# A change to a kernel

A Trainium2 kernel in raw Bass. Each change is traced through the code before it is run; then its result is given, and at the end why.

## The inputs

From the reference program:

~~~python
D_MODEL = 1024
BATCH = 1
SEQ = 256
DEPTH = 2
N_A = DEPTH // 2
N_B = DEPTH - N_A
HEAD_DIM = 64
MIX_WIDTH = D_MODEL
MEM_HEADS = 4
MEM_WIDTH = MEM_HEADS * HEAD_DIM
MEM_LEN = 256
CONV_CH = MIX_WIDTH - MEM_WIDTH
CONV_K = 3
NSA_HEADS = CONV_CH // HEAD_DIM
NSA_KV_GROUPS = 2
NSA_HPG = NSA_HEADS // NSA_KV_GROUPS
N_BRANCH = 3
NSA_Q_WIDTH = NSA_HEADS * HEAD_DIM
NSA_GATE_WIDTH = NSA_HEADS * N_BRANCH
CMP_LEN = 32
CMP_STRIDE = 16
CMP_HIDDEN = 256
SEL_BLOCK = 64
SEL_TOPK = 16
N_LOCAL_SEL = 2
WINDOW = 512
Q_BLOCK = 128
REL_BUCKETS = 32
REL_MAX_DIST = 1024
FF_DIM = 4 * D_MODEL
EPS = 1e-6
NEG = -1e30
FORCE_SCORE = 1e4
DEPTH_2 = 1
CHUNK = 64
NORM_EPS = 1e-6
RWKV_HEAD = 64
RWKV_WIDTH = D_MODEL
RWKV_HEADS = RWKV_WIDTH // RWKV_HEAD
DECAY_LORA = 64
AAA_LORA = 64
GATE_LORA = 128
RWKV_GN_EPS = 64e-5
RWKV_SPLITS = (RWKV_WIDTH, 2 * RWKV_WIDTH, 3 * RWKV_WIDTH, 3 * RWKV_WIDTH + DECAY_LORA, 3 * RWKV_WIDTH + DECAY_LORA + AAA_LORA)
SSD_WIDTH = 2 * D_MODEL
def setup_inputs(seed=0):
    out = dict(first_inputs(seed))
    for name, value in second_inputs(seed + 1).items():
        if name != "x":
            out[name + "_2"] = value
    return out
def setup_inputs(seed=0):
    import zlib
    import numpy as np
    out = dict(_drawn_inputs(seed))
    spreads = {}
    factors = {'b_q_gain': 5.214,
     'k_gain': 3.906,
     'mem_norm': 4.303,
     'mem_q_gain': 8.0,
     'mem_k_gain': 4.683,
     'b_gate_2': 3.558,
     'rwkv_w_decay_2': 4.713,
     'rwkv_k_k_2': 8.729,
     'rwkv_ln_g_2': 5.847,
     'rwkv_ln_b_2': 8.0,
     'ssd_norm_g_2': 3.428,
     'b_router_group_2': 38.469,
     'b_router_expert_2': 42.945,
     'cmp_pos': 2.811,
     'rwkv_r_k_2': 4.353,
     'ffn_norm_g_2': 4.361}
    for name, (base, spread) in spreads.items():
        noise = np.random.default_rng([zlib.crc32(name.encode()), seed]).standard_normal(out[name].shape)
        drawn = base * np.exp(spread * noise) if base else spread * noise
        out[name] = jnp.asarray(drawn.astype(out[name].dtype))
    for name, factor in factors.items():
        out[name] = (out[name] * factor).astype(out[name].dtype)
    return out
~~~

## The kernel

This version passes the check below. Parts that the changes do not touch are left out, as marked.

~~~python
from contextlib import ExitStack, contextmanager
import numpy as np
import concourse.bass as bass
from concourse import mybir
F32 = mybir.dt.float32
F32R = mybir.dt.float32r
BF16 = mybir.dt.bfloat16
I32 = mybir.dt.int32
ALU = mybir.AluOpType
ACT = mybir.ActivationFunctionType
AX = mybir.AxisListType
P = 128
S = 256
# ... lines 14 to 16 left out
HD = 64
# ... lines 18 to 29 left out
NC = S // CMP_S - 1
# ... lines 31 to 36 left out
CH = S // CT
R_COLS = 3 * RW + 2 * LORA + P
SW = 2048
SH = SW // HD
SG = 4
# ... lines 42 to 46 left out
RING = 4
SLOTS = 64
FAR = 1024.0
UC = 512
# ... lines 51 to 114 left out
        _, kc, cols = self.src[n]
# ... lines 116 to 121 left out
        before = [u for u in range(n - RING, -1, -RING) if self.src[u] is not None][:1]
        assert not before or before[0] < end
        if before and before[0] in self.done:
# ... lines 125 to 127 left out
    def prefetch(self, sp, end, ahead=0):
# ... lines 129 to 132 left out
def program(nc, a, out, at, dumps=()):
    with ExitStack() as ctx:
# ... lines 135 to 157 left out
        ps = ctx.enter_context(nc.psum_tensor("ps", [P, 8, 512], F32))
# ... lines 159 to 163 left out
        def c_(name):
            lo, hi = at[name]
            return const[:, lo:hi]
        ident = c_("ident")
# ... lines 168 to 173 left out
                    def _(sp):
                        sp.dma_start(dd, t[tuple(slice(None) for _ in t.shape)]).then_inc(ds, 16)
                        sp.wait_ge(ds, 16)
# ... lines 177 to 188 left out
        def mlp_units(layer):
            v = []
            for j in range(FF // UC):
                v.append(kxn(a["w_up"][layer], 0, D, j * UC, UC))
                v.append(kxn(a["w_down"][layer], j * UC, UC, 0, D))
# ... lines 194 to 221 left out
        for e in range(NE):
# ... lines 223 to 228 stand in the diff
            loaded = sem(name + "_loaded")
            n_banks = 8
            bank = lambda j: ps[:, j % n_banks]
            nth = [sum(on_vector(i) == on_vector(j) for i in range(j + 1)) for j in range(n_jobs)]
            with meeting() as block:
                @block.tensor
                def _(pe):
                    for j in range(n_jobs):
                        if j >= n_banks:
                            b = j - n_banks
                            pe.wait_ge(free_v if on_vector(b) else free_a, nth[b])
                        produce(pe, j, bank(j)).then_inc(full, 1)
                    for u, j in dict(uses).items():
                        stream.done[u] = (full, j + 1)
                @block.vector
                def _(dve):
                    chain = Chain(dve, chain_v)
                    for j in range(n_jobs):
                        if on_vector(j):
                            dve.wait_ge(full, j + 1)
                            consume(dve, j, bank(j), chain, True).then_inc(free_v, 1)
                @block.scalar
                def _(act):
                    chain = Chain(act, chain_a)
                    for j in range(n_jobs):
                        if not on_vector(j):
                            act.wait_ge(full, j + 1)
                            consume(act, j, bank(j), chain, False).then_inc(free_a, 1)
                @block.sync
                def _(sp):
                    for dst, src in loads:
                        sp.dma_start(dst, src).then_inc(loaded, 16)
                    if uses:
                        stream.prefetch(sp, max(dict(uses)) + 1, ahead)
# ... lines 263 to 269 stand in the diff
            followed, next_hi = sem(name + "_followed"), sem(name + "_next_hi")
            half_chunks = KD // 2
            n_banks = 8
            bank = lambda j: ps[:, j % n_banks]
            nth = lambda j: sum(on_vector(i) == on_vector(j) for i in range(j + 1))
            n_pieces = 2 * len(units)
            groups = sorted({first + h * half_chunks for _, first, _ in units for h in range(2)})
            whole = [], []
            n_full = n_used = 0
            for _, _, products in units:
# ... lines 280 to 283 left out
                n_full += len(done)
                n_used += not done
                whole[1].append((full, n_full) if done else (used, n_used))
            with ExitStack() as on:
# ... lines 288 to 292 left out
                def piece(n):
                    u = units[n // 2][0]
# ... lines 295 to 302 left out
                def programme(split_w, split_h, empty, later=None, split_next=None):
# ... lines 304 to 311 left out
                    for n in range(len(units)):
# ... lines 313 to 315 left out
                        if early and n == len(units) - 1:
# ... lines 317 to 325 left out
                with meeting() as block:
                    if on_pool:
                        @block.gpsimd
                        def _(pool):
# ... lines 330 to 335 stand in the diff
                                for step, (job, kind, c0, width, t, first, last) in \
                                        [(s, p) for s in steps(2 * n + half) for p in products]:
# ... lines 338 to 342 left out
                                    if half == 0 and first and job >= n_banks:
                                        b = job - n_banks
                                        pe.wait_ge(free_v if on_vector(b) else free_a, nth(b))
# ... lines 346 to 357 left out
                                    if last and half == 1:
# ... lines 359 to 364 stand in the diff
                        def split_w(n, s):
                            u = units[n // 2][0]
# ... lines 367 to 374 left out
                        def empty(j):
                            if not on_vector(j):
                                act.wait_ge(full, j + 1)
                                consume(act, j, bank(j), chain, False).then_inc(free_a, 1)
                            if act_then:
                                act.wait_ge(free_v, nth(j))
                                act_then(act, j).then_inc(followed, 1)
                        def split_next():
                            w, raw, u = early
# ... lines 384 to 388 left out
                    def _(dve):
# ... lines 390 to 400 left out
                        def empty(j):
                            if on_vector(j):
                                dve.wait_ge(full, j + 1)
                                consume(dve, j, bank(j), chain, True).then_inc(free_v, 1)
                        def later(j):
                            dve.wait_ge(followed, j + 1)
                            dve_then(dve, j, chain)
                        def split_next():
                            w, raw, u = early
# ... lines 410 to 412 left out
                        programme(split_w, split_h, empty, later if dve_then else None, split_next)
                    @block.sync
                    def _(sp):
                        for dst, source in loads:
                            sp.dma_start(dst, source).then_inc(loaded, 16)
                        for n, (u, _, _) in enumerate(units):
                            stream.done[u] = (w_lo, 2 * (n + 1) + 2)
                        stream.prefetch(sp, units[-1][0] + 1, ahead)
                        if loads:
                            sp.wait_ge(loaded, 16 * len(loads))
# ... lines 423 to 474 left out
        for name, _, n in gain_rows:
# ... lines 476 to 479 left out
        def gain(name, i=0, n=HD):
            lo = g_at[name][0] + i
            return gains[:, lo:lo + n]
# ... lines 483 to 491 left out
        def opening(mem, rows, table, hb, kn, kv, sq, st):
# ... lines 493 to 506 left out
            on_pool = [r for r in row_list if r[0]]
            x_banks = [4, 5, 6, 7, 0, 1, 2, 3]
            keys = lambda l: kv[:, l, :, 0:MW]
            with meeting() as block:
# ... lines 511 to 642 left out
                def _(pe):
# ... lines 644 to 665 left out
                    pe.wait_ge(rows_landed, 16 * len(on_pool))
# ... lines 667 to 669 left out
                    pe.matmul(ps[0:NH, 6, :], table[0:NBK + 1, :], c_("hot")[0:NBK + 1, :],
# ... lines 671 to 691 left out
        def norm(name, src, outs, scaled=None, sync=None):
            with ExitStack() as on:
# ... lines 694 to 701 left out
                with meeting() as block:
# ... lines 703 to 718 left out
                    def _(dve):
# ... lines 720 to 726 left out
                        for c in range(KD):
# ... lines 728 to 731 left out
                            for n, (gname, g0, (hi, lo)) in enumerate(in_parts):
                                dve.wait_ge(led, c * len(in_parts) + n + 1)
                                dve.scalar_tensor_tensor(lo[:, c, :], ps[:, c, 0:S], col(gname, g0 + c),
# ... lines 735 to 740 stand in the diff
                            pe.transpose(ps[:, c, 0:P], scaled[:, 0, c * P:(c + 1) * P], ident)
                        pe.wait_ge(scaled_a, 1)
                        for c in range(KD):
                            pe.transpose(ps[:, c, P:S], scaled[:, 1, c * P:(c + 1) * P], ident).then_inc(turned, 1)
                    @block.gpsimd
                    def _(pool):
                        pool.wait_ge(squares, NT)
                        pool.tensor_scalar(stat[:, 0, :], stat[:, 0, :], EPS, None, ALU.add).then_inc(squares, 1)
                        pool.wait_ge(squares, NT + 1)
                        pool.tensor_tensor(stat[:, 1, :], stat[:, 0, :], c_("minus_half")[:, 0:NT], ALU.pow)\
                            .then_inc(rooted, 1)
                    @block.sync
# ... lines 753 to 761 stand in the diff
                        act.activation(sq, src, ACT.Square, scale=HD ** -0.5 / k).then_inc(sums, 1)
                    for n, (dst, src, sq, st, g, k) in enumerate(items):
                        act.wait_ge(means, 2 * n + 2)
                        act.activation(st[:, 1], st[:, 0], ACT.Sqrt).then_inc(roots, 1)
                @block.vector
                def _(dve):
                    for n, (dst, src, sq, st, g, k) in enumerate(items):
# ... lines 769 to 772 left out
                    for dst, src in copies:
                        dve.tensor_copy(dst, src)
                    at = 0
                    for n, (dst, src, sq, st, g, k) in enumerate(items):
# ... lines 777 to 788 left out
        def attention(name, items, cat, cT=None):
            n = len(items)
# ... lines 791 to 794 left out
            for i, it in enumerate(items):
# ... lines 796 to 798 left out
            small = any(it["kind"] == "c" for it in items)
            deep = 3
            with ExitStack() as on:
# ... lines 802 to 815 left out
                def segments(buf, i):
                    it = items[i]
                    return buf[:, i % deep, 0:2 * it["per"]]
                def packed(i):
                    it = items[i]
                    return probs[:, i % deep, 0:2 * it["per"] * it["keys"]]
                with meeting() as block:
                    @block.tensor
                    def _(pe):
                        def scores(i):
                            it = items[i]
                            if i >= 2:
                                if items[i - 2]["kind"] == "mem":
# ... lines 829 to 834 left out
                        def turn(i):
                            it = items[i]
# ... lines 837 to 847 left out
                        def values(i):
                            it = items[i]
# ... lines 850 to 856 left out
                                p_t = cT[:, it["t"], b * P:(b + 1) * P] if where == "c" else pT[:, i % 2, b * P:(b + 1) * P]
                                mm = pe.matmul(dst, v, p_t, start=begin, stop=end)
# ... lines 859 to 867 stand in the diff
                                values(i - 1)
                    @block.vector
                    def _(dve):
                        chain = Chain(dve, chain_sem)
                        def maxima(i):
                            it = items[i]
# ... lines 874 to 904 left out
                        def scale(i):
                            it = items[i]
# ... lines 907 to 922 left out
                        def take(i):
                            it = items[i]
# ... lines 925 to 988 left out
        def add_projection(name, u0, src, early=None):
# ... lines 990 to 1010 left out
                def _(pe):
                    for c in range(chunks):
                        if c >= 8:
                            pe.wait_ge(left, c - 7)
                        for t in range(NT):
                            mm = pe.transpose(ps[:, c % 8, t * P:(t + 1) * P], src[:, t, c * P:(c + 1) * P], ident)
                        mm.then_inc(turned, 1)
                @block.scalar
                def _(act):
                    for c in range(chunks):
                        act.wait_ge(turned, c + 1)
                        act.activation(pair[0][:, c, :], ps[:, c % 8, 0:S], ACT.Copy, scale=scale(c) if scale else 1.0)\
                            .then_inc(led, 1)
                @block.vector
                def _(dve):
                    for c in range(chunks):
                        dve.wait_ge(led, c + 1)
                        dve.scalar_tensor_tensor(pair[1][:, c, :], ps[:, c % 8, 0:S], scale(c) if scale else 1.0,
                                                 pair[0][:, c, :].bitcast(F32), ALU.mult, ALU.subtract)\
                            .then_inc(left, 1)
        def close_sums(pe, closed=None):
            nought = c_("noughts").bitcast(BF16)
# ... lines 1033 to 1037 left out
        def mlp(layer, h_both, w_first):
# ... lines 1039 to 1047 left out
            ups, rest, rect, squared, hid_hi, hid_lo, downs, closed, w_hi, w_lo = \
                (sem(f"mlp{layer}_{s}") for s in ("ups", "rest", "summed", "squared", "hid_hi", "hid_lo", "downs",
# ... lines 1050 to 1052 left out
            with ExitStack() as on:
# ... lines 1054 to 1068 left out
                with meeting() as block:
                    @block.tensor
                    def _(pe):
                        nought = c_("noughts").bitcast(BF16)
# ... lines 1073 to 1107 left out
                    def _(act):
# ... lines 1109 to 1131 left out
                        act.activation(begun[:, 0:1], c_("noughts")[0:1, 0:1], ACT.Copy).then_inc(w_hi, 2)
# ... lines 1133 to 1140 left out
                    def _(dve):
# ... lines 1142 to 1161 left out
                        dve.tensor_copy(begun[:, 1:2], c_("noughts")[0:1, 0:1]).then_inc(w_lo, 2)
# ... lines 1163 to 1175 left out
                    def _(sp):
                        stream.prefetch(sp, u0)
                        with sp.Fori(0, trips - 1) as i:
                            for n in range(RING):
                                sp.wait_ge(w_lo, i * (body * pieces) + 2 * (n + 1))
                                sp.dma_start(stream.view(u0 + n), (up_v, down_v)[n % 2][i + 1, n // 2])\
                                    .then_inc(stream.sems[n], 16)
                        for n in range(RING):
                            stream.done[u0 + n_units - RING + n] = (w_lo, (trips - 1) * body * pieces + 2 * (n + 1))
                        stream.issued = u0 + n_units
                        stream.prefetch(sp, u0 + n_units)
        def conv_layer(kn, first):
            with ExitStack() as on:
# ... lines 1189 to 1203 left out
                units = [(u0 + n, 0, products[4 * n:4 * n + 4]) for n in range(5)]
# ... lines 1205 to 1213 left out
                def query_norm(dve, t, chain):
# ... lines 1215 to 1218 left out
                    g = gain("mem_q_gain").unsqueeze(1).broadcast_to(shape)
# ... lines 1220 to 1232 left out
                def query_roots(pool, taken, nth):
                    for t in range(NT):
                        pool.wait_ge(taken, nth(q_job + t))
                        pool.tensor_scalar(st[:, 0, t], st[:, 0, t], 1.0, EPS * HD, ALU.mult, ALU.add)\
                            .then_inc(q_added, 1)
                        pool.wait_ge(q_added, t + 1)
# ... lines 1239 to 1245 stand in the diff
                        src = (qn[:, t], kn[:, 1, t])[of]
# ... lines 1247 to 1252 left out
                early = mlp_first(0, first)
                add_projection("out0", unit["out0"], cat, early)
                return early[0]
        def memory_queries(layer, q, qT):
            with ExitStack() as on:
                qn = sb("mq_n", [P, NT, MW], on=on)
# ... lines 1259 to 1265 stand in the diff
            return dict(
                kind="mem", t=t, per=2, keys=M, factors=[], taker="scalar",
                scores=[(a_, k * M, M, qT[rows(a_), k, t * P:(t + 1) * P], mem_kT[rows(a_), layer, k, :])
                        for k in range(2) for a_ in range(2)],
                values=[(chunk0 + k, a_, mem_v[:, layer, kt, (2 * k + a_) * HD:(2 * k + a_ + 1) * HD],
# ... lines 1271 to 1278 left out
        def shared_kv(sh, hkv):
            with ExitStack() as on2:
# ... lines 1281 to 1303 left out
                    return copy(eng, vector, kv[:, t, second * 2 * P:(second + 1) * 2 * P], bank[:, 0:2 * P])
                stage("kv", 2 + 2 * NT, produce, consume, on_vector=lambda j: j < 2 or j % 2 == 0,
# ... lines 1306 to 1311 stand in the diff
                            for g in range(G):
                                for part in range(2):
                                    src = pair[:, i, g, part * CMP_S:part * CMP_S + NC * CMP_S]\
                                        .rearrange("p (c l two) -> p l c two", c=NC, two=2)[:, :, :, 0]
                                    pos = col("cmp_pos", i * CMP_L // 2 + part * half, half)
                                    dve.tensor_tensor(flat[:, i, part * half:(part + 1) * half, g * NC:(g + 1) * NC],
                                                      src, pos.unsqueeze(2).broadcast_to([P, half, NC]), ALU.add)
# ... lines 1319 to 1326 left out
                stage("cmp1", 2, mlp1, lambda eng, j, bank, chain, vector:
                      eng.activation(hidden[:, j, :], bank[0:G * NC, 0:CMP_H], ACT.Gelu_apprx_tanh),
                      on_vector=lambda j: False, uses={u1: 0, u1 + 1: 1})
# ... lines 1330 to 1355 left out
                stage("cmp2", 2, mlp2, take2, on_vector=lambda j: True)
                sq = sb("kn_sq", [P, 3, NT, G, HD], on=on2)
                st = sb("kn_st", [P, 3, 2, NT, G], on=on2)
                items = [([cdup[:, :, w].unsqueeze(1) for w in range(2)], kc[:, :, :, :], sq[0:NC, 2, 0:1],
                          st[0:NC, 2, :, 0:1], gain("k_gain", 0)[0:NC, :], 1.0)]
                for b in range(2):
                    src = heads(kv[:, :, 2 * b * P:(2 * b + 1) * P])
                    items.append(([dup[:, b, :, :, w] for w in range(2)], src, sq[:, b], st[:, b],
                                  gain("k_gain", (1 + b) * HD), 1.0))
                head_norm("kn", items, copies=[(sh["v"][b][:, :, :], kv[:, :, (2 * n + 1) * P:(2 * n + 2) * P])
# ... lines 1366 to 1384 left out
        def nsa_layer(sh, first):
            with ExitStack() as on:
# ... lines 1387 to 1426 left out
                items = []
# ... lines 1428 to 1466 left out
                early = mlp_first(1, first)
                add_projection("out1", unit["out1"], cat, early)
                return early[0]
        def rwkv(by_a):
            with ExitStack() as on:
# ... lines 1472 to 1477 left out
                with ExitStack() as on2:
# ... lines 1479 to 1488 left out
                    split_stage("rwkv_in", feature_products(u0, n_ch), consume, hT, on_vector=lambda j: True,
# ... lines 1490 to 1508 left out
                with meeting() as block:
                    @block.tensor
                    def _(pe):
                        for n in range(CH):
                            for c in range(RC):
                                for hp in range(2):
                                    mm = pe.matmul(ps[rows(hp), n, c * CT:(c + 1) * CT], y_of[rows(hp), n, c, :],
                                                   c_("ident64")[rows(hp), :], start=True, stop=True)
                            mm.then_inc(turned, 1)
                    @block.scalar
                    def _(act):
                        for n in range(CH):
                            act.wait_ge(turned, n + 1)
                            act.activation(pair[0][:, :, n * CT:(n + 1) * CT],
                                           ps[:, n].rearrange("p (c s) -> p c s", c=RC), ACT.Copy).then_inc(led, 1)
                    @block.vector
                    def _(dve):
                        for n in range(CH):
                            dve.wait_ge(led, n + 1)
                            part = slice(n * CT, (n + 1) * CT)
                            dve.tensor_tensor(pair[1][:, :, part], ps[:, n].rearrange("p (c s) -> p c s", c=RC),
                                              pair[0][:, :, part].bitcast(F32), ALU.subtract)
                project("up_rwkv", unit["up_rwkv"], None, by_a, pair=pair)
        def rwkv_prepare(on, lora, r, k, v, w_da, w_g, qr, bh, kh, kk, carry, bonus, gate):
# ... lines 1533 to 1548 left out
            ident64 = c_("ident64")
# ... lines 1550 to 1552 left out
            units = lambda z, h: z[:, h * half * CH:(h + 1) * half * CH, :]
            wide = lambda v, n: v.unsqueeze(2).broadcast_to([P, n, S])
            chunks = lambda z, h: part(z, h).rearrange("p c (n s) -> p (c n) s", n=CH)
# ... lines 1556 to 1569 stand in the diff
                            mm = pe.matmul(ps[:, 4, t * RH + 2 * c:t * RH + 2 * c + 2], tmp[:, c, t * P:(t + 1) * P],
                                           c_("headsel"), start=True, stop=True)
                    mm.then_inc(lengths, 1)
                    pe.wait_ge(up_out, 2 * RC)
                    for n in range(CH):
                        for c in range(RC):
                            for hp in range(2):
# ... lines 1577 to 1582 stand in the diff
                            for t in range(NT):
                                lo = (c % 2) * S + t * P
# ... lines 1585 to 1602 left out
                def _(act):
# ... lines 1604 to 1618 left out
                    for h in range(2):
                        s_ = units(sums, h)
                        q_, r_ = units(qr, h)[:, :, 0:CT], units(qr, h)[:, :, CT:]
# ... lines 1622 to 1637 left out
                def _(dve):
# ... lines 1639 to 1642 left out
                    for c in range(RC):
                        dve.wait_ge(up_out, 2 * c + 1)
                        last = dve.tensor_tensor_scan(sums[:, c * CH:(c + 1) * CH, :].rearrange("p n s -> p (n s)"),
                                                      c_("restart"), dec[:, c, :], 0.0, ALU.mult, ALU.add)
# ... lines 1647 to 1681 left out
                def _(pool):
                    chain = Chain(pool, chain_p)
                    chain(pool.tensor_scalar(keep[:, :], col("k_a", 0, RC), -1.0, 1.0, ALU.mult, ALU.add))
                    for c in range(RC):
                        pool.wait_ge(up_out, 2 * c + 2)
                        last = pool.tensor_scalar(kh[:, c, :], aa[:, c, :], col("k_a", c), keep[:, c:c + 1],
                                                  ALU.mult, ALU.add)
                    last.then_inc(khat, 1)
        def rwkv_chunks(on, v, r, k, gate, bonus, qr, bh, kh, kk, carry):
# ... lines 1691 to 1792 left out
                def _(pe):
                    for n, (g, p, s) in enumerate(order):
                        if s >= 0:
                            pe.wait_ge(taken, n - 1)
                            products(pe, g, p, s).then_inc(made, 1)
# ... lines 1798 to 1856 left out
            with meeting() as block:
                @block.tensor
                def _(pe):
                    for n in range(CH):
                        for s in range(3):
                            for p in range(2):
                                if s == 2:
                                    pe.wait_ge(seq_taken, at_step[(n, 1, p)])
                                if (n, s, p) in at_step:
                                    if before(n, s, p):
                                        pe.wait_ge(seq_taken, before(n, s, p))
                                    sequence(pe, n, s, p).then_inc(seq_made, 1)
                        for p in range(2):
# ... lines 1870 to 1875 stand in the diff
                    wide = lambda z: z.unsqueeze(2).broadcast_to([P, RC, HD])
                    def step(n, s, p):
# ... lines 1878 to 1933 left out
        def ssd(keep):
            HG = SH // SG
            GW = SW // SG
            with ExitStack() as on:
# ... lines 1938 to 1941 left out
                with ExitStack() as on2:
                    dts = sb("ssd_dt", [SH, 6, S], on=on2)
                    xT = sb("ssd_xT", [P, SW // P, S], on=on2)
                    nx, nb = SW // P, 2 * SG
                    n_raw = 3
                    raws = sb("ssd_raw", [P, n_raw, S], on=on2)
                    part = lambda j: xT[:, j, :] if j < nx else bc[:, j - nx, :]
                    chunk_bank = lambda j: ps[:, (j // 2) % 6, (j % 2) * S:(j % 2 + 1) * S]
                    full, raw_out, tapped, tap_chain, opened, x_turned, xs_out = \
                        (sem("xbc_" + s) for s in ("full", "raw_out", "tapped", "tap_chain", "opened", "x_turned", "xs_out"))
# ... lines 1952 to 1962 left out
                    with meeting() as block:
                        @block.tensor
                        def _(pe):
# ... lines 1966 to 1980 left out
                            def turn_x(i4):
                                pe.wait_ge(opened, 4 * i4 + 4)
                                for t in range(NT):
                                    if i4:
                                        pe.wait_ge(xs_out, 2 * i4 + t - 1)
# ... lines 1986 to 1991 left out
                            for n in range(6):
                                unit_products(n)
                                if 1 <= n <= nx // 4:
                                    turn_x(n - 1)
                            pe.wait_ge(dt_made, 1)
                            pe.wait_ge(xs_out, nx // 2 - 1)
                            for i, src in enumerate((z_, u_)):
                                for t in range(NT):
# ... lines 2000 to 2005 stand in the diff
                                if n < 2:
# ... lines 2007 to 2016 left out
                            def first_tap(j):
# ... lines 2018 to 2020 left out
                                act.activation(part(j), chunk_bank(j), ACT.Identity, bias=col("ssd_conv_b", j),
                                               scale=col("ssd_conv_w", 3 * (nx + nb) + j))
# ... lines 2023 to 2027 left out
                            def take_x(i4):
                                for t in range(NT):
                                    act.wait_ge(x_turned, 2 * i4 + t + 1)
                                    act.activation(xs[:, t, i4 * 512:(i4 + 1) * 512], ps[:, 6 + t], ACT.Copy)\
                                        .then_inc(xs_out, 1)
# ... lines 2033 to 2039 left out
                            for n in range(6):
# ... lines 2041 to 2047 left out
                                if 2 <= n <= nx // 4 + 1:
# ... lines 2049 to 2113 left out
                        def _(sp):
                            stream.done[ud] = (dt_full, 1)
                            for n in range(6):
                                stream.done[u0 + n] = (w_lo, 2 * (n + 1) + 1)
                            stream.prefetch(sp, u0 + 3)
                            sp.wait_ge(dt_made, 1)
                            sp.dma_start(acs_row, u_).then_inc(row_out, 16)
                            stream.prefetch(sp, u0 + 6)
                            sp.wait_ge(row_out, 16)
# ... lines 2123 to 2145 left out
                incl = c_("strict_incl")[:, P:]
                per_head = lambda z: z.rearrange("p (h d) -> p h d", d=HD)
                wide = lambda z: z.unsqueeze(2).broadcast_to([P, HG, HD])
                with meeting() as block:
                    @block.sync
                    def _(sp):
                        for q in range(2 * SG):
                            if q >= 2:
                                sp.wait_ge(segs, (q - 1) * HH)
                            sp.dma_start(acs[:, q % 2, :, :], bass.AP(acs_row.tensor, q * HH * S, [[0, P], [1, HH * S]])
                                         .rearrange("p (h s) -> p h s", h=HH)).then_inc((rows_in, rows_in2)[q % 2], 16)
                        for g in range(SG):
                            stream.done[uz + g] = (z_made, NT * (g + 1))
                        stream.prefetch(sp, uz + SG)
                    @block.tensor
                    def _(pe):
# ... lines 2162 to 2172 left out
                        for g in range(SG):
# ... lines 2174 to 2179 stand in the diff
                            if g >= 2:
# ... lines 2181 to 2248 left out
                    def _(pool):
                        for g in range(SG):
                            pool.wait_ge(means, g + 1)
                            pool.tensor_tensor(st[:, 1, g], st[:, 0, g], c_("minus_half")[:, 0:NT], ALU.pow)\
                                .then_inc(roots, 1)
                    @block.vector
                    def _(dve):
# ... lines 2256 to 2272 left out
                        def weigh(h):
# ... lines 2274 to 2315 left out
                        for h in range(SH):
# ... lines 2317 to 2321 left out
                            weigh(h)
# ... lines 2323 to 2341 left out
        def project(name, u0, src, dst, parts=1, pair=None, depth=3, loads=()):
            units = [(u0 + half * parts + r, r * KD, [(half * NT + t, "token", 0, UC, t, r == 0, r == parts - 1)
                                                      for t in range(NT)])
                     for half in range(2) for r in range(parts)]
            split_stage(name, units, lambda eng, j, bank, chain, vector:
                        copy(eng, vector, dst[:, j % NT, (j // NT) * UC:(j // NT + 1) * UC], bank),
                        src, pair=pair, depth=depth, loads=loads)
        def merge(by_a, by_b, bias, gates):
            with ExitStack() as on:
# ... lines 2351 to 2353 left out
                def weigh(dve, j, chain):
# ... lines 2355 to 2359 left out
                        dve.tensor_tensor(part(by_a), part(by_a), src, ALU.add)
                split_stage("gate", token_products(ug, 4), lambda eng, j, bank, chain, vector:
# ... lines 2362 to 2368 stand in the diff
                add_projection("out2", unit["out2"], mT)
        NR = NG + NE
# ... lines 2371 to 2380 left out
        def router(flag, scaled, h_tok, rank, wr, gate_parts, eye, rows, stored):
            with ExitStack() as on:
# ... lines 2383 to 2405 left out
                before = c_("strict_incl")[:, 0:P]
                with meeting() as block:
                    @block.tensor
                    def _(pe):
# ... lines 2410 to 2412 left out
                        nought = c_("noughts").bitcast(BF16)
                        for b in range(4, 8):
                            pe.matmul(ps[:, b], nought[:, 0:P], nought[:, 0:UC], start=True, stop=False)
                        pe.wait_ge(feature_out, 1)
# ... lines 2417 to 2422 stand in the diff
                        pe.matmul(ps[:, 2, NE:2 * NE], before, flat(mask, 1), start=False, stop=True)\
# ... lines 2424 to 2429 left out
                        pe.matmul(ps[0:1, 0, S:S + 1], c_("ones")[:, 0:1], late_any[:, :], start=True,
# ... lines 2431 to 2445 left out
                    def _(dve):
# ... lines 2447 to 2464 left out
                        first_max(gsel[:, :, :], gl, s1[:, 0, :], c_("desc4"), shape4, None, s1[:, 1, :])
# ... lines 2466 to 2479 left out
                        first_max(one[:, 0], pr[:, :, :], s1[:, 0, :], c_("desc8"), shape8, None, s1[:, 1, :])
                        chain(dve.tensor_scalar(t8[:, :, :], one[:, 0], -2.0, None, ALU.mult))
                        chain(dve.tensor_tensor(left[:, :, :], pr[:, :, :], t8[:, :, :], ALU.add))
                        first_max(one[:, 1], left[:, :, :], s1[:, 2, :], c_("desc8"), shape8, None, s1[:, 1, :])
# ... lines 2484 to 2528 left out
                    def _(sp):
                        sp.wait_ge(taken, 1)
                        sp.dma_start(gate_row, rows[:, :]).then_inc(stored, 16)
# ... lines 2532 to 2540 left out
        def experts_stage(h_tok, rank_col, more, landed_more, gate_parts, eye, rows_stored, final_row, final_landed):
# ... lines 2542 to 2547 left out
            with ExitStack() as on:
# ... lines 2549 to 2579 left out
                with meeting() as block:
# ... lines 2581 to 2641 left out
                    def _(act):
# ... lines 2643 to 2650 left out
                        act.activation(y_hi[:, :], c_("noughts"), ACT.Copy).then_inc(y_out, 1)
# ... lines 2652 to 2657 left out
                    def _(dve):
# ... lines 2659 to 2692 left out
                        dve.tensor_copy(y_lo[:, :], c_("noughts")).then_inc(y_rest, 1)
                        dve.tensor_copy(spread[:, 1, :], c_("noughts")[:, 0:S]).then_inc(spread_ready, 1)
# ... lines 2695 to 2707 left out
                    def _(sp):
                        stream.prefetch(sp, u0)
                        sp.dma_start(final_row[:, :], everywhere(a["final_norm_g_2"], D)).then_inc(final_landed, 16)
                        sp.wait_ge(rows_stored, 16)
                        for n in range(n_slots, 3 * NE):
                            e, kind = divmod(n - n_slots, 3)
                            sp.wait_ge(lowered if kind == 2 else grown, e + 1)
                            sp.dma_start(slot(n), stream.src[u0 + n][0]).then_inc(landed(n), 16)
# ... lines 2716 to 2771 left out
                    def _(act):
                        with act.If(any_late(act)):
                            with act.Fori(0, trips) as i:
                                for b in range(body):
                                    for m in range(nb):
                                        act.wait_ge(grown, i * (body * 2 * nb) + (b * 2 * nb + m + 1))
                                        act.activation(both(act_, m), ps[:, m], ACT.Silu).then_inc(opened, 1)
# ... lines 2779 to 2824 left out
        def final_norm(row, landed):
            with ExitStack() as on:
# ... lines 2827 to 2831 left out
                with meeting() as block:
                    @block.sync
                    def _(sp):
                        for t in range(NT):
                            sp.wait_ge(done, t + 1)
                            sp.dma_start(out[0, t * P:(t + 1) * P, :], y[:, t, :]).then_inc(stored, 16)
                        sp.wait_ge(stored, 16 * NT)
                    @block.scalar
                    def _(act):
                        act.activation(sq[:, 0, :], x[:, 0, :], ACT.Square, scale=D ** -0.5, accum_out=st[:, 0, 0:1])\
                            .then_inc(sums, 1)
                    @block.vector
                    def _(dve):
                        dve.scalar_tensor_tensor(sq[:, 1, :], x[:, 1, :], 1.0 / D, x[:, 1, :], ALU.mult, ALU.mult,
                                                 accum_out=st[:, 0, 1:2]).then_inc(sums, 1)
                        dve.wait_ge(rooted, 1)
                        dve.wait_ge(landed, 16)
                        for t in range(NT):
                            dve.scalar_tensor_tensor(y[:, t, :], x[:, t, :], st[:, 1, t:t + 1], row[:, :],
                                                     ALU.mult, ALU.mult).then_inc(done, 1)
                    @block.gpsimd
                    def _(pool):
                        pool.wait_ge(sums, NT)
                        pool.tensor_scalar(st[:, 0, :], st[:, 0, :], EPS, None, ALU.add).then_inc(sums, 1)
                        pool.wait_ge(sums, NT + 1)
                        pool.tensor_tensor(st[:, 1, :], st[:, 0, :], c_("minus_half")[:, 0:NT], ALU.pow).then_inc(rooted, 1)
# ... lines 2858 to 2862 left out
        ahead = ctx.enter_context(ExitStack())
# ... lines 2864 to 2944 left out
~~~

## The check

Each version is built for the chip and then run in the instruction-level simulator with its race detector on. The run must end, and the outputs must be finite and agree with the reference within bounds. A version can fail by a data race, a semaphore race, a deadlock, NaN or inf, wrong values, a read of memory that it has not written, or a refusal by the build. The simulator fills memory that was never written with NaN and refuses most reads of bytes that still belong to an earlier tile.

## Change 1, to the kernel above

~~~diff
--- before.py
+++ after.py
@@ -223,6 +223,10 @@
             experts += [(a["w_exp_gate_2"][e], KD, DE), (a["w_exp_up_2"][e], KD, DE), (a["w_exp_down_2"][e], DE // P, D)]
         plan("moe", *experts)
         stream.count()
+        def keep_warm(pe, n, bank=7):
+            nought = c_("noughts").bitcast(BF16)
+            for _ in range(n):
+                pe.matmul(ps[:, bank], nought[:, 0:P], nought[:, 0:UC], start=True, stop=True)
         def stage(name, n_jobs, produce, consume, on_vector=lambda j: j % 2 == 0, uses=(), loads=(), ahead=0):
             full, free_v, free_a = sem(name + "_full"), sem(name + "_free_v"), sem(name + "_free_a")
             chain_v, chain_a = sem(name + "_chain_v"), sem(name + "_chain_a")
@@ -263,7 +267,7 @@
                     if loads:
                         sp.wait_ge(loaded, 16 * len(loads))
         def split_stage(name, units, consume, src, pair=None, depth=3, on_vector=lambda j: j % 2 == 0, loads=(),
-                        act_then=None, dve_then=None, on_pool=None, early=None, ahead=0):
+                        act_then=None, dve_then=None, on_pool=None, early=None, ahead=0, warm_after=0):
             full, used, free_v, free_a = (sem(f"{name}_{s}") for s in ("full", "used", "free_v", "free_a"))
             w_hi, w_lo, h_hi, h_lo = (sem(f"{name}_{s}") for s in ("w_hi", "w_lo", "h_hi", "h_lo"))
             chain_v, chain_a, loaded = sem(name + "_chain_v"), sem(name + "_chain_a"), sem(name + "_loaded")
@@ -330,6 +334,7 @@
                             on_pool(pool, free_v, nth)
                     @block.tensor
                     def _(pe):
+                        keep_warm(pe, 8)
                         for n, (u, first_chunk, products) in enumerate(units):
                             for half in range(2):
                                 _, w = piece(2 * n + half)
@@ -359,6 +364,10 @@
                                         mm.then_inc(full, 1)
                                 if half == 0 or not products[-1][6]:
                                     mm.then_inc(used, 1)
+                        if warm_after:
+                            quiet = max(0, n_full - n_banks)
+                            pe.wait_ge(free_v if on_vector(quiet) else free_a, nth(quiet))
+                            keep_warm(pe, warm_after, quiet % n_banks)
                     @block.scalar
                     def _(act):
                         chain = Chain(act, chain_a)
@@ -735,6 +744,7 @@
                                                          hi[:, c, :].bitcast(F32), ALU.mult, ALU.subtract)
                     @block.tensor
                     def _(pe):
+                        keep_warm(pe, 11)
                         for c in range(KD):
                             if c % 4 == 0:
                                 pe.wait_ge(scaled_v, c // 4 + 1)
@@ -753,9 +763,12 @@
                     def _(sp):
                         if sync:
                             sync(sp)
-        def head_norm(name, items, copies=()):
+        def head_norm(name, items, copies=(), warm=26):
             sums, means, roots, scale = (sem(f"{name}_{s}") for s in ("squares", "means", "roots", "scale"))
             with meeting() as block:
+                @block.tensor
+                def _(pe):
+                    keep_warm(pe, warm)
                 @block.scalar
                 def _(act):
                     for dst, src, sq, st, g, k in items:
@@ -859,9 +872,12 @@
                             mm.then_inc(given, 1)
                         for i in range(min(2, n)):
                             scores(i)
+                        keep_warm(pe, 8)
                         for i in range(n + 1):
                             if i + 2 < n:
                                 scores(i + 2)
+                            if 0 < i < 3 and n > 2:
+                                keep_warm(pe, 4)
                             if i < n:
                                 turn(i)
                             if i:
@@ -1239,7 +1255,7 @@
                         pool.tensor_tensor(st[:, 1, t], st[:, 0, t], c_("minus_half")[:, 0:MH], ALU.pow)\
                             .then_inc(q_roots, 1)
                 split_stage("a_in", units, consume, hT, on_vector=lambda j: j >= nconv, on_pool=query_roots,
-                            ahead=RING - 1)
+                            ahead=RING - 1, warm_after=20)
                 def turn(pe, j, bank):
                     of, pair = divmod(j, MW // P)
                     for t in range(NT):
@@ -1259,7 +1275,7 @@
                 sq = sb("mq_sq", [P, NT, MW], on=on)
                 st = sb("mq_st", [P, 2, NT, MH], on=on)
                 head_norm(f"mq{layer}", [([heads(qn)], heads(q), heads(sq), st,
-                                          gain("mem_q_gain", layer * HD), HD ** -0.5)])
+                                          gain("mem_q_gain", layer * HD), HD ** -0.5)], warm=12)
                 turn_into(f"mq_turn{layer}", qn, MW // P, qT)
         def memory_item(layer, t, qT, chunk0, empty):
             rows = lambda parity: slice(parity * HD, (parity + 1) * HD)
@@ -1306,6 +1322,9 @@
                       uses={u0: 1 + NT, u0 + 1: 1 + 2 * NT})
                 half = CMP_S // 2
                 with meeting() as block:
+                    @block.tensor
+                    def _(pe):
+                        keep_warm(pe, 10)
                     @block.vector
                     def _(dve):
                         for i in range(2):
@@ -1556,14 +1575,18 @@
             with meeting() as block:
                 @block.tensor
                 def _(pe):
+                    keep_warm(pe, 9)
                     pe.wait_ge(opened, 1)
                     for j in range(2 * RC):
                         c, which = divmod(j, 2)
+                        if j == 4:
+                            keep_warm(pe, 14)
                         lo = which * LORA
                         if j >= 4:
                             pe.wait_ge(up_out, j - 3)
                         pe.matmul(ps[:, j % 4, 0:S], w_da[lo:lo + LORA, c * P:(c + 1) * P], lora[lo:lo + LORA, 0, :],
                                   start=True, stop=True).then_inc(up, 1)
+                    keep_warm(pe, 8)
                     pe.wait_ge(squared, 2)
                     for t in range(NT):
                         for c in range(RC):
@@ -1577,6 +1600,7 @@
                                 mm = pe.matmul(ps[head(hp), n, tok(c)], v[head(hp), c, tok(n)], ident64[head(hp), :],
                                                start=True, stop=True)
                         mm.then_inc(v_turned, 1)
+                    keep_warm(pe, 6)
                     pe.wait_ge(inverted, 1)
                     for b in range(4):
                         for c in (2 * b, 2 * b + 1):
@@ -1870,6 +1894,7 @@
                             if n:
                                 pe.wait_ge(y_out, 2 * (n - 1) + p + 1)
                             outputs(pe, n, p).then_inc(y_made, 1)
+                    keep_warm(pe, 28, 0)
                 @block.vector
                 def _(dve):
                     chain = Chain(dve, work)
@@ -2000,6 +2025,8 @@
                                     lo = (i * NT + t) * SH
                                     mm = pe.transpose(ps[:, 6, lo:lo + SH], src[:, t * P:(t + 1) * P], ident[0:SH, 0:SH])
                             mm.then_inc(dt_turned, 1)
+                            pe.wait_ge(xs_out, nx // 2)
+                            keep_warm(pe, 24)
                         @block.scalar
                         def _(act):
                             def split_w(n, s):
@@ -2174,6 +2201,7 @@
                             pe.matmul(ps[:, g, 0:S], bc[:, g, 0:P], bc[:, SG + g, :], start=True, stop=True)
                             pe.matmul(ps[:, g, S:3 * P], bc[:, g, P:], bc[:, SG + g, P:], start=True, stop=True)\
                                 .then_inc(cb_made, 1)
+                        keep_warm(pe, 14)
                         pe.wait_ge(cb_taken, SG)
                         for g in range(SG):
                             w = stream.arrived(pe, uz + g)
@@ -2362,7 +2390,7 @@
                             eng.tensor_tensor(gate_of(j), bank, bias[:, cols_of(j)], ALU.add),
                             hT, on_vector=lambda j: True,
                             act_then=lambda act, j: act.activation(gate_of(j), gate_of(j), ACT.Sigmoid),
-                            dve_then=weigh)
+                            dve_then=weigh, warm_after=26)
             with ExitStack() as on:
                 mT = sb("mergedT", [P, KD, S], on=on)
                 turn_into("merge_turn", by_a, KD, mT)
@@ -2417,6 +2445,7 @@
                         for t in range(NT):
                             mm = pe.transpose(ps[:, 1, t * NR:(t + 1) * NR], lgT[:, t * P:(t + 1) * P], ident[0:NR, 0:NR])
                         mm.then_inc(logits_in, 1)
+                        keep_warm(pe, 28, 3)
                         pe.wait_ge(masked, NT)
                         pe.matmul(ps[:, 2, 0:NE], before, flat(mask, 0), start=True, stop=True)
                         pe.matmul(ps[:, 2, NE:2 * NE], c_("ones"), flat(mask, 0), start=True, stop=False)
~~~

### Trace

1. The diff, hunk by hunk.
- `keep_warm(pe, n, bank=7)`: n zero matmuls over all 512 columns of one PSUM bank.
- `split_stage`: parameter `warm_after`; 8 warm matmuls at the start in bank 7; a guarded tail in bank `quiet % n_banks`.
- `norm`: 11 in bank 7 before the transposes.
- `head_norm`: a new tensor block, 26 by default, bank 7.
- `attention`: 8 in bank 7 after the first scores, 4 more at i = 1 and i = 2.
- `a_in` gets tail 20; `mq` gets `warm=12`; the compression block gets a tensor queue of 10.
- `rwkv_prepare`: 9, 14, 8 and 6 in bank 7. `rwkv_chunks`: 28 in bank 0 at the end.
- `ssd`: a wait `xs_out >= nx // 2` and 24 in bank 7; later 14 in bank 7.
- `merge` gate: tail 26. Router: 28 in bank 3.

2. Is the operand legal and written? `c_("noughts").bitcast(BF16)` with slices `0:P` and `0:UC` has the same form as the router's `pe.matmul(ps[:, b], nought[:, 0:P], nought[:, 0:UC], start=True, stop=False)`. The output is 512 fp32, which the Trainium skill's PSUM page gives as exactly one 2 KiB bank. `noughts` lies in the same `const` as `ident`, which `norm`'s own PE code reads with no separate landing wait. Each call zeroes its bank and sets written bits. Data is lost only if the bank holds a live sum or a result not yet read, and a conflict needs another engine's access to that bank that nothing orders against the call.

3. Start of `split_stage`. The 8 matmuls precede every product, so in this block bank 7 has no reader yet. Job 7 is the first to use it, and its first product comes later on the same PE queue. The Trainium skill's TensorE page says matmuls start and complete in program order. `free_v` and `free_a` waits apply only for `job >= n_banks`, so job 7 has none and needs none against PE. Sources are `hT` or a `pair` in SBUF in the printed callers. Earlier blocks are separated by `meeting()`, whose body is left out; existing code already reuses banks from block to block without semaphore waits.

4. Does the tail of `a_in` hit an unread job? The units are `products[4 * n:4 * n + 4]` for n = 0..4, so 20 products if each finishes a job in its single unit. Then n_full = 20 and quiet = 12, bank 4. Jobs 12 to 19 occupy banks 4, 5, 6, 7, 0, 1, 2, 3. Job 4, also bank 4, was freed before job 12 began. The wait `nth(quiet)` counts the jobs of job 12's own consumer up to and including 12, and `consume(...).then_inc(free_v, 1)` or its `free_a` twin supplies that count. No later job is in bank 4. Each semaphore is raised by one engine in queue order, so the target is not met by a foreign increment.

5. Tail of the gate. If `token_products(ug, 4)` gives 4 units by 2 token tiles, there are 8 jobs: quiet = 0, bank 0, wait `free_v >= 1`. The consumer reads `bank` in one `tensor_tensor` into `gate_of(j)`; the sigmoid then reads `gate_of(j)`, which is not the bank. The vector's first job depends on `full`, already raised by PE before the tail, so no cycle forms.

6. `norm`. The transposes fill `ps[:, c]` for c = 0..7, and bank 7 is filled last, at c = 7, behind the 11 matmuls on PE. The scalar and vector readers of `ps[:, c, 0:S]` stand behind `turned` and `led`. Transposes overwrite, so zeros leave no trace.

7. `head_norm` and compression. The printed head-norm operations read `src`, `sq`, `st` and gains; `heads(q)` and `heads(kv[...])` are SBUF copies. The compression adds read `pair` and write `flat`. Neither uses PSUM in its printed lines, so a tensor queue with no waits has no partner to collide with.

8. `attention`. Do scores, turns or values use bank 7 at these points? The bank choices are in left-out lines. The order is scores 0, 1, warm; i = 0: scores 2, turn 0; i = 1: scores 3, warm, turn 1, values 0; i = 2: scores 4, warm, turn 2, values 1. At the last warm call only values 0 has been issued. If value results alternate two banks ending in 7, bank 7 is first used by values 1, behind the call, and the limit `0 < i < 3` fits that. Scores or a turn in bank 7 would break it, and no printed line shows either. This stays open but unsupported.

9. `rwkv_prepare`. The up products use `j % 4`, banks 0 to 3; at j = 4 the warm burst goes to bank 7 while scalar or vector reads banks 0 to 3. Head sums go to bank 4. The v turns use `ps[head(hp), n, ...]`, n = 0..3. The burst of 6 then precedes the `inverted` wait and the last loop over b. No printed earlier write or read touches bank 7, so the bursts run ahead of any use.

10. End of `rwkv_chunks`, bank 0, unguarded. At n = 3, PE passes `pe.wait_ge(seq_taken, at_step[(n, 1, p)])` for p = 0 and 1, even if step 2 is absent there. So sequence step 1 has been evacuated for both. The outputs' bank is left out; a read of outputs in bank 0 would collide, since `y_out` of the last chunk is not awaited. Choosing 0 rather than the default 7 suggests outputs lie high, but the code printed does not decide it.

11. `ssd` first block. `take_x` raises `xs_out` twice for each of 4 values of i4, eight in total, and `nx // 2` = 16 / 2 = 8. The eighth is the read of `ps[:, 6 + t]` at t = 1, bank 7. `turn_x(3)` is issued at n = 4, well before the wait, so all transposes the scalar needs exist. Scalar calls `take_x` for n = 2..5; its previous target 7 differs by one copy with no new PE dependency in between. `chunk_bank` stays in banks 0 to 5 and dt turns in bank 6. Both collision and deadlock close.

12. `ssd` second block. The cb products lie in banks 0 to 3; vector or scalar may be reading those while bank 7 is zeroed. The z products and heads come after `cb_taken`. No earlier reader of bank 7 is printed.

13. Router. Are the open sums wiped? Banks 4 to 7 are started with `start=True, stop=False`; the new call names bank 3, and `first_mm` clears only its own bank by the Trainium skill's PSUM page. Logits turn in bank 1, ranks in bank 2, and bank 0 serves later. Bank 3's other users, if any, are left out. The default bank 7 would have destroyed an open sum had anything been added to it by then; the explicit 3 keeps the call out of the banks opened with `stop=False`.

14. Weighing. No printed line gives a certain fault. The riskiest new accesses are the guarded ones in shared banks: bank 7 in `ssd`, closed by `pe.wait_ge(xs_out, nx // 2)`, and the split tails, closed by the `nth(quiet)` wait. The residue is attention's bank 7 and bank 0 after the last outputs, where the bank lines are absent. The forecast is a pass.

Verdict before the run: it passes the check (chance of passing: 81 in 100).

### Result

The version passed the check.

## Why change 1 passed

A near version failed with a data race:

~~~text
PsumBankConflict: PSUM bank conflict (core 0): PE WRITE(ps) and the earlier DVE READ(ps) both use PSUM bank 0, partitions 0-31, and nothing orders them: the earlier instruction is DVE instruction #73 and engine PE is only synchronized with DVE instructions through #52.
Prior Instruction I-1053 : DVE TensorCopy wait:S[a_in_full_28_2]>=17 out=[dt.float32@conv_q_set:[[512, 128], [1, 256]]] in=[dt.float32@ps_set:[[4096, 128], [1, 256]]]  update:S[a_in_chain_v_28_10]++1
[cut]
~~~

From that version to this one:

~~~diff
--- before.py
+++ after.py
@@ -366,5 +366,5 @@
                                     mm.then_inc(used, 1)
                         if warm_after:
-                            quiet = units[0][2][0][0]
+                            quiet = max(0, n_full - n_banks)
                             pe.wait_ge(free_v if on_vector(quiet) else free_a, nth(quiet))
                             keep_warm(pe, warm_after, quiet % n_banks)
@@ -2026,4 +2026,5 @@
                                     mm = pe.transpose(ps[:, 6, lo:lo + SH], src[:, t * P:(t + 1) * P], ident[0:SH, 0:SH])
                             mm.then_inc(dt_turned, 1)
+                            pe.wait_ge(xs_out, nx // 2)
                             keep_warm(pe, 24)
                         @block.scalar
@@ -2445,5 +2446,5 @@
                             mm = pe.transpose(ps[:, 1, t * NR:(t + 1) * NR], lgT[:, t * P:(t + 1) * P], ident[0:NR, 0:NR])
                         mm.then_inc(logits_in, 1)
-                        keep_warm(pe, 28)
+                        keep_warm(pe, 28, 3)
                         pe.wait_ge(masked, NT)
                         pe.matmul(ps[:, 2, 0:NE], before, flat(mask, 0), start=True, stop=True)
~~~

The riskiest place is the tail of `split_stage`: 20 zero matmuls after `a_in`, in a bank that DVE or ACT may still be reading. `quiet = max(0, n_full - n_banks)` keeps it right. Job `quiet` is the oldest of the last eight jobs, and `bank = lambda j: ps[:, j % n_banks]` gives its bank no later user. `pe.wait_ge(free_v if on_vector(quiet) else free_a, nth(quiet))` therefore waits for that bank's last reader. With 20 jobs, `quiet` is 12, in bank 4.

The near version had `quiet = units[0][2][0][0]`, the first job. The message names a read of bank 0 with `wait:S[a_in_full_28_2]>=17`. By `dve.wait_ge(full, j + 1)` that is job 16, and 16 % 8 = 0. Waiting for the first job's release does not order PE behind job 16; PE was only synchronized through DVE #52, while the reader is #73. The bank rule is on the Trainium skill's PSUM page: two engines on one bank and quadrant must be ordered.

Two further lines changed since the near version, whose message does not reach them. `pe.wait_ge(xs_out, nx // 2)` waits for all eight copies; the earlier wait covered seven, and the eighth reads bank 7. `keep_warm(pe, 28, 3)` avoids banks 4 to 7, which the router opens with `stop=False`.

On a chip. No chip run of this version is shown, and a pass in the simulator leaves that open.

The trace in hindsight. The forecast was right. Step 4 decided it: bank 4 after job 12, with jobs 16 to 19 in banks 0 to 3, and the near version's message confirms that job 16 reads bank 0. Step 11 recounts correctly: 2 × 4 = 8 copies, and 16 / 2 = 8. 

Step 13's "would have destroyed an open sum" needs something added to bank 7 by then: the printed router lines between the opening and the call add nothing to the zeros that open it, and the near version, which had that line, was stopped earlier, at `a_in`. Step 4's 20 jobs and steps 8 and 10 rested on lines left out. The pass settles, for the simulator, that the attention bursts in bank 7 and the `keep_warm(pe, 28, 0)` tail collide with nothing.

To carry over. When filler matmuls are added behind a loop that rotates through PSUM banks, check that the wait names the last job to use the chosen bank, not the first.
